# A change to a kernel

A Trainium2 kernel in Tile. Each change is traced through the code before it is run; then its result is given, and at the end why.

## The inputs

From the reference program:

~~~python
D_MODEL = 1024
BATCH = 1
SEQ = 512
DEPTH = 2
CHUNK = 64
Q_BLOCK = 128
PLE_DIM = 256
RMS_EPS = 1e-6
SSM_GROUP_CH = 16
SSM_GROUPS = 16
SSM_WIDTH = SSM_GROUPS * SSM_GROUP_CH
SSM_STATE = 64
FOX_HEADS = 4
FOX_HEAD_DIM = 64
MLA_HEADS = 4
MLA_NOPE_DIM = 64
MLA_ROPE_DIM = 32
MLA_V_DIM = 64
MLA_Q_LORA = 192
MLA_KV_LORA = 128
ROPE_BASE = 10000.0
CHK_HEADS = 4
CHK_HEAD_DIM = 64
LEFT_CHUNKS = 8
REL_CLIP = 256
N_BRANCHES = 4
BRANCH_WIDTH = 256
IN_SIZES = (SSM_WIDTH,
            FOX_HEADS * FOX_HEAD_DIM, FOX_HEADS * FOX_HEAD_DIM, FOX_HEADS * FOX_HEAD_DIM, FOX_HEADS,
            MLA_Q_LORA, MLA_KV_LORA, MLA_ROPE_DIM,
            CHK_HEADS * CHK_HEAD_DIM, CHK_HEADS * CHK_HEAD_DIM, CHK_HEADS * CHK_HEAD_DIM)
D_IN = sum(IN_SIZES)
D_FF = 2816
N_EXPERTS = 8
TOP_K = 2
D_FF_EXPERT = 1408
MOE_BLOCK = 256
N_DENSE = (DEPTH + 1) // 2
N_MOE = DEPTH // 2
kernel_name = "hybrid_streaming_encoder_block"
~~~

## The kernel

This version passes the check below. Parts that the changes do not touch are left out, as marked.

~~~python
# ... lines 1 to 5 stand in the diff
from concourse import mybir
from concourse._compat import with_exitstack
F = mybir.dt.float32
FR = mybir.dt.float32r
BF = mybir.dt.bfloat16
I32 = mybir.dt.int32
AF = mybir.ActivationFunctionType
OP = mybir.AluOpType
AX = mybir.AxisListType
PSUM = bass.MemoryType.PSUM
DRAM = bass.MemoryType.DRAM
D = 1024
S = 512
NT = 4
NK = 8
# ... lines 21 to 23 left out
NE = 8
# ... lines 25 to 33 left out
NX = 6
NR = NE * 192 + NX * 128
@with_exitstack
def trunk(ctx, tc, I, out, dbg=None):
    nc = tc.nc
    act = nc.scalar.activation
    tt = nc.vector.tensor_tensor
    ts = nc.vector.tensor_scalar
    stt = nc.vector.scalar_tensor_tensor
    gts = nc.gpsimd.tensor_scalar
    gtt = nc.gpsimd.tensor_tensor
    mm = nc.tensor.matmul
    def new_pool(name, bufs=1, space=None, side="left"):
        if space is None:
            return tc.tile_pool(name=name, bufs=bufs, side=side, reuse_waits="tile")
        return tc.tile_pool(name=name, bufs=bufs, space=space)
    def pool(name, bufs, space=None):
        return ctx.enter_context(new_pool(name, bufs, space))
    const = pool("const", 1)
    stat = pool("stat", 1)
    wp = pool("wp", 4)
# ... lines 55 to 58 left out
    dr = pool("dr", 1, DRAM)
    def bank_a():
        return pa.tile([128, 512], F, name="a", tag="a")
    def bank_b():
        return pb.tile([128, 512], F, name="b", tag="b")
    X = []
    for t in range(NT):
        X.append(stat.tile([128, D], F, name=f"x{t}"))
# ... lines 67 to 73 stand in the diff
            load_x(t)
    ident = cst[:, 0:128]
    invf = cst[:, 384:385]
    sgn = cst[:, 385:386]
    qa_a, qa_b = cst[:, 386:387], cst[:, 387:388]
    ka_a, ka_b = cst[:, 388:389], cst[:, 389:390]
    iota8 = cst[:, 392:400]
    rev8 = cst[:, 400:408]
# ... lines 82 to 88 stand in the diff
        raw = p.tile([128, slot], F, name="wraw", tag=tag + "raw", bufs=raw_bufs)
        hi = p.tile([128, slot], FR, name="whi", tag=tag + "hi", bufs=bufs)
        lo = p.tile([128, slot], FR, name="wlo", tag=tag + "lo", bufs=bufs)
        r = raw[:, :n]
        if len(src.shape) == 3:
            r = r.rearrange("p (a b) -> p a b", a=src.shape[1])
        nc.sync.dma_start(out=r, in_=src)
        act(hi[:, :n], raw[:, :n], AF.Copy)
        tt(out=lo[:, :n], in0=raw[:, :n], in1=hi[:, :n].bitcast(F), op=OP.subtract)
# ... lines 98 to 105 left out
    def at(w, *i):
        return w[0][i], w[1][i]
    ALL = slice(None)
    def mm3(o, a, b, start, stop):
        mm(o, a[0], b[0], start=start, stop=False)
        mm(o, a[0], b[1], start=False, stop=False)
        mm(o, a[1], b[0], start=False, stop=stop)
    def split(ps, hi, lo, scale=None):
        if scale is None:
            act(hi, ps, AF.Copy)
            tt(out=lo, in0=ps, in1=hi.bitcast(F), op=OP.subtract)
        else:
            act(hi, ps, AF.Copy, scale=scale)
            stt(lo, ps, scale, hi.bitcast(F), op0=OP.mult, op1=OP.subtract)
# ... lines 120 to 124 left out
    def norm_rows(t, gb, xn):
        ss = small.tile([128, 1], F, name="ss", tag="ss", bufs=4)
        act(xn, X[t], AF.Square, accum_out=ss)
        r = rstd_of(ss, 1, D)
        stt(xn, X[t], r[:, 0:1], gb, op0=OP.mult, op1=OP.mult)
    def gain_rows(src, np_):
        gb = np_.tile([128, D], F, name="gb", tag="gb", bufs=1)
        nc.sync.dma_start(out=gb, in_=src.to_broadcast([128, D]))
        return gb
    def to_T(xn, t, hT):
        for h in range(2):
            ps = bank_b()
            for k in range(4):
                nc.tensor.transpose(ps[:, k * 128:(k + 1) * 128],
                                    xn[:, (4 * h + k) * 128:(4 * h + k + 1) * 128], ident)
            p3 = ps.rearrange("p (k q) -> p k q", k=4)
            split(p3, hT[0][:, 4 * h:4 * h + 4, t * 128:(t + 1) * 128],
# ... lines 142 to 160 stand in the diff
        ts(n, th, 1.0 / TWO_PI, MAGIC, op0=OP.mult, op1=OP.add)
        ts(n, n, MAGIC, None, op0=OP.subtract)
        stt(r, n, -C1, th, op0=OP.mult, op1=OP.add)
        stt(r, n, -C2, r, op0=OP.mult, op1=OP.add)
# ... lines 165 to 315 left out
        e1 = p.tile([128, 4, 64], F, name="e1", tag="bz")
# ... lines 317 to 421 left out
        ps = bank_a()
# ... lines 423 to 426 left out
    def rows_k(chunks, nper, width, hT, nk, consume, **kw):
        pss = [bank_a() for _ in range(NT)]
        for k in range(nk):
            if k % nper == 0:
                w = load(chunks(k // nper), [128, min(nper, nk - k), width], **kw)
            for t in range(NT):
                q = slice(t * 128, (t + 1) * 128)
# ... lines 434 to 448 stand in the diff
            tt(out=xs, in0=xs, in1=ps, op=OP.add)
        return f
    def attention(ap, kind, qT, kT, V, vh, yps, a, T):
        for b in range(4):
# ... lines 453 to 461 left out
            src = s
            if kind == "chk":
                sb = ap.tile([128, S], F, name="sb", tag="sb", bufs=2)
                tt(out=sb[:, :n], in0=s[:, :n], in1=T[:, S - n:S], op=OP.add)
                src = sb
# ... lines 467 to 475 left out
            if b % 2:
                act(PT[:, :n], pt[:, :n], AF.Copy)
            else:
                nc.vector.tensor_copy(PT[:, :n], pt[:, :n])
# ... lines 480 to 490 stand in the diff
            yp = ay_stack.enter_context(new_pool("yp"))
            A = [ab.tile([128, S], F, name=f"A{m}") for m in range(NK)]
            bg = ab.tile([128, 4, NK], F, name="bg")
# ... lines 494 to 497 left out
            def gates(bi, dst):
                g = []
                for m in range(NK):
# ... lines 501 to 504 left out
                    t_ = dst(m)
# ... lines 506 to 527 left out
            cqa = ap0.tile([128, S], F, name="cqa")
            cqb = ap0.tile([64, S], F, name="cqb")
            ckv = ap0.tile([128, S], F, name="ckv")
# ... lines 531 to 543 stand in the diff
                    act(jk, TK[:, t, 4:196], AF.Square, accum_out=ss[:, t:t + 1])
                    act(jk[:, :128], TK[:, t, 196:324], AF.Square, accum_out=ss[:, 4 + t:5 + t])
                rq = rstd_of(ss[:, 0:4], 4, 192)
# ... lines 547 to 568 left out
                r2 = tmp.tile([64, S], F, name="r2", tag="u")
# ... lines 570 to 584 left out
                    nc.vector.tensor_copy(kf[:, :, r::32], z)
                p_f = bank_b()
                for t in range(NT):
# ... lines 588 to 593 stand in the diff
            def values(idx):
                V = ap.tile([128, NT, 256], F, name="V", tag="V", bufs=2)
                rows_k(lambda c: I["w_in_v"][l, idx, c], 4, 256, hT, NK,
# ... lines 597 to 618 left out
                def con(dst, sc, c0, c1):
                    def f(ps):
                        for a in range(2):
                            h = 2 * pr + a
                            nc.vector.memset(dst[a][64:96], 0.0)
                            act(dst[a][0:64], ps[64 * a:64 * a + 64], AF.Copy, scale=sc)
                            r = slice(32 * h, 32 * h + 2)
                            ts(dst[a][64:66], cum[r], c0[r], c1[r], op0=OP.mult, op1=OP.add)
                    return f
# ... lines 628 to 647 left out
                        r2 = tmp.tile([64, S], F, name="r2", tag="u")
# ... lines 649 to 697 left out
            mT = hT
            for m in range(NK):
                split(A[m], mT[0][:, m, :], mT[1][:, m, :], scale=0.5)
# ... lines 701 to 786 stand in the diff
        def T3(nm):
            return rt.tile([128, NT, NE], F, name=nm)
        def T2(nm):
            return rt.tile([128, NT], F, name=nm)
        def bt(a):
# ... lines 792 to 800 stand in the diff
        nc.vector.tensor_copy(tk2[:, :, 0], tokid[:, 0:1].to_broadcast([128, NT]))
# ... lines 802 to 818 stand in the diff
        for i in range(2):
            m_ = T2(f"m{i}")
            o_ = T3(f"oh{i}")
            fi = T2(f"fi{i}")
# ... lines 823 to 832 left out
        tt(out=sel, in0=oh[0], in1=oh[1], op=OP.add)
        ps = bank_b()
# ... lines 835 to 843 left out
        pos = pc[:, 0:32].rearrange("p (t e) -> p t e", t=NT)
        cnt = pc[:, 32:40]
        ief = rt.tile([1, 16], F, name="ief")
        iei = rt.tile([1, 16], I32, name="iei")
        nc.vector.tensor_copy(iei[:, 0:8], cnt[0:1])
# ... lines 849 to 881 stand in the diff
        ring += [pair([128, 1024], f"r{i}") for i in range(NRING - 4)]
        raws = [wp.tile([128, 1024], F, name="wraw", tag="wraw", bufs=2) for _ in range(2)]
        raws += [p.tile([128, 1024], F, name=f"raw{i}") for i in range(NRAW - 2)]
        pa_ = [bank_a() for _ in range(4)]
        pd = [bank_b() for _ in range(2)]
        pdb, pub = bank_b(), bank_b()
        heA = [pair([128, NK, 128], f"heA{i}") for i in range(2)]
        heB = [p.tile([128, NK, 64], F, name=f"heB{i}") for i in range(2)]
# ... lines 890 to 894 left out
        for i in (0, 1, 0, 2, 1, 2):
            up_ = not (i in [x[1] for x in SEQ])
            if up_:
                SEQ += [("u", i, k) for k in range(NK)]
# ... lines 899 to 905 stand in the diff
            kind, i, k = SEQ[n % NP]
            e = n // NP
            if kind == "u":
                a = (I["moe_w13a"], i) if i < 2 else (I["moe_w13b"], 0)
                src = a[0][e, a[1], k] if er is None else a[0][bass.ds(er, 1), a[1], k].rearrange("o p f -> p (o f)")
            else:
                f = FCH[i][0] + k * 128
# ... lines 913 to 921 stand in the diff
            n = xg.shape[0]
            per = 512 // n
            for h in range(NK // per):
                for k in range(per):
                    nc.tensor.transpose(banks[h][:, k * n:(k + 1) * n],
                                        xg[:, (per * h + k) * 128:(per * h + k + 1) * 128], ident[0:n, 0:n])
                p3 = banks[h].rearrange("p (k q) -> p k q", k=per)
                if n == 128:
                    split(p3, he[0][:, per * h:per * h + per, :], he[1][:, per * h:per * h + per, :])
                else:
# ... lines 932 to 942 stand in the diff
                cs = [slice(x * fw, (x + 1) * fw) for x in range(2)]
                st = he
                dst = (pa_[2 * (i % 2)][:, :fw], pa_[2 * (i % 2) + 1][:, :fw]) if b == 0 else \
                    (pub[0:64, :fw], pub[64:128, :fw])
                first, last = k == 0, k == NK - 1
            else:
# ... lines 949 to 951 left out
                first, last = i == 0 and k == 0, i == 2 and k == fw // 128 - 1
# ... lines 953 to 967 left out
        def turn(i, b):
            nb = FCH[i][1] // 128
            n, t_, bank, g = ((128, tA, pa_[2 * (i % 2)], gA), (64, tB, pub, gB))[b]
            g = g[i % 2]
            for f in range(nb):
                nc.tensor.transpose(bank[:, f * n:(f + 1) * n], t_[i % 2][0:n, f * 128:(f + 1) * 128], ident[0:n, 0:n])
            p3 = bank[:, :nb * n].rearrange("p (k q) -> p k q", k=nb)
            if b == 0:
                split(p3, g[0][:, 0:nb, :], g[1][:, 0:nb, :])
            else:
# ... lines 978 to 984 stand in the diff
            else:
                yb = p.tile([128, 512], F, name="yb")
# ... lines 987 to 994 stand in the diff
                    n = base + state["cut"] + AHEAD
                    if n < total:
                        cut(n)
                    state["cut"] += 1
# ... lines 999 to 1007 stand in the diff
                    evac(SEQ[j][1], 0)
                done()
            def B(j):
# ... lines 1011 to 1048 left out
            for j in range(4):
# ... lines 1050 to 1053 left out
                    T(2, 1)
                if j == 2 and er is None:
                    tokens(e + 1)
            for j in range(3):
# ... lines 1058 to 1064 stand in the diff
        for t_ in tA + tB:
            nc.gpsimd.memset(t_[:, 0:1], 0.0)
        for t_ in heB + gB:
            nc.gpsimd.memset(t_[:, 0, 0:1], 0.0)
        for pr_ in heA + gA:
            for t_ in pr_:
# ... lines 1071 to 1077 stand in the diff
        token_ids(list(range(1, NE)), pub)
        cv = [nc.values_load(iei[:, e:e + 1], min_val=0, max_val=S) for e in range(NE)]
        tokens(0)
        nx = rt.tile([128, NE], F, name="nx")
        inc = rt.tile([128, NE], F, name="inc")
        ts(nx, cnt, 192.0, None, op0=OP.is_gt)
# ... lines 1084 to 1089 stand in the diff
        ts(c2, c2, 7.0, 64.0, op0=OP.add, op1=OP.mult)
        c1 = rt.tile([128, NE], F, name="c1")
        ts(c1, iota8, -64.0, 896.0, op0=OP.mult, op1=OP.add)
        w1_, w3 = T3("w1_"), T3("w3")
        stt(w3, be(iota8), 128.0, pos, op0=OP.mult, op1=OP.add)
        stt(w1_, pos, 128.0, be(c1), op0=OP.is_ge, op1=OP.mult)
# ... lines 1096 to 1101 stand in the diff
            tt(out=pk, in0=w3, in1=oh[i], op=OP.mult)
# ... lines 1103 to 1117 stand in the diff
        ts(g1, g2, 1.0, None, op0=OP.add)
# ... lines 1119 to 1184 stand in the diff
    o = {}
    C = np.ascontiguousarray
    o["x"] = C(f["x"].reshape(S, D))
# ... lines 1188 to 1191 left out
    wt = np.concatenate(cols, axis=-1)
    o["w_in_T"] = C(wt.reshape(L, 8, 128, 10, 128).transpose(0, 3, 2, 1, 4)).reshape(L, 10, 128, 1024)
    tk = w[..., 1024:1380]
# ... lines 1195 to 1199 left out
    are = st(f["ssm_a_re"]).transpose(0, 2, 3, 1).reshape(L, 128, 8)
# ... lines 1201 to 1222 left out
    parts = [nope[:, :, 0:2].reshape(L, 192, 128), nope[:, :, 2:4].reshape(L, 192, 128)]
# ... lines 1224 to 1226 left out
        parts.append(np.concatenate([a, b], axis=-1))
# ... lines 1228 to 1235 left out
    idx = np.clip(p_ + 384 - j_, -256, 256) + 256
# ... lines 1237 to 1240 left out
    def rows(a):
        return C(a.reshape(L, 4, 2, 128, 2, 512).transpose(0, 4, 1, 3, 2, 5)).reshape(L, 2, 4, 128, 1024)
# ... lines 1243 to 1253 left out
    wb = w13[..., 1024:].reshape(NE, 8, 128, 2, 1, 384)
    o["moe_w13b"] = C(wb.transpose(0, 4, 1, 2, 3, 5)).reshape(NE, 1, 8, 128, 768)
    o["moe_w2"] = f["moe_w2"][0]
# ... lines 1257 to 1263 stand in the diff
    c[:, 256:384] = (i[:, None] < i[None, :])
    c[:, 384] = INV_FREQ[(i % 32) % 16]
    c[:, 385] = np.where((i % 32) < 16, -1.0, 1.0)
# ... lines 1267 to 1269 left out
    c[:, 392:400] = np.arange(8)
    c[:, 400:408] = 8 - np.arange(8)
    c[:, 408:412] = i[:, None] + 128 * np.arange(4)
# ... lines 1273 to 1279 stand in the diff
def kernel(**inputs):
    import concourse.bacc as _bacc
    from concourse.bass_utils import run_bass_kernel_spmd as _run
# ... lines 1283 to 1293 left out
~~~

## The check

Each version is built for the chip and then run in the instruction-level simulator with its race detector on. The run must end, and the outputs must be finite and agree with the reference within bounds. A version can fail by a data race, a semaphore race, a deadlock, NaN or inf, wrong values, a read of memory that it has not written, or a refusal by the build. The simulator fills memory that was never written with NaN and refuses most reads of bytes that still belong to an earlier tile. Tile gives a tile its slot at its first write; tiles of one tag take their slots in the order in which the code first writes them, while other ready work may be reordered; a deadlock over slots is found when the kernel is built.

## Change 1, to the kernel above

~~~diff
--- before.py
+++ after.py
@@ -1,5 +1,6 @@
 import math
 from contextlib import ExitStack
+from types import SimpleNamespace
 import numpy as np
 import concourse.bass as bass
 import concourse.tile as tile
@@ -67,7 +68,7 @@
     def load_x(t):
         nc.sync.dma_start(out=X[t], in_=I["x"][t * 128:(t + 1) * 128, :])
     load_x(0)
-    cst = const.tile([128, 720], F, name="cst")
+    cst = const.tile([128, 787], F, name="cst")
     def load_rest():
         nc.sync.dma_start(out=cst, in_=I["consts"])
         for t in range(1, NT):
@@ -82,7 +83,8 @@
     tokid = cst[:, 408:412]
     ones8 = cst[:, 428:436]
     mhalf = cst[:, 492:500]
-    iota192 = cst[:, 528:720]
+    iota256 = cst[:, 528:784]
+    slots = cst[:, 784:787]
     def load(src, shape, pool=None, bufs=None, raw_bufs=2, slot=1024, tag="w"):
         n = int(np.prod(shape[1:]))
         p = wp if pool is None else pool
@@ -142,19 +144,31 @@
                   hT[1][:, 4 * h:4 * h + 4, t * 128:(t + 1) * 128])
     def hT_tiles(p):
         return (p.tile([128, NK, S], FR, name="hT_hi"), p.tile([128, NK, S], FR, name="hT_lo"))
-    def norm_T(gsrc, hp, rows_out=None, after_gain=None):
-        hT = hT_tiles(hp)
-        with new_pool("norm", side="right") as np_:
-            gb = gain_rows(gsrc, np_)
-            if after_gain is not None:
-                after_gain()
-            for t in range(NT):
-                xn = np_.tile([128, D], F, name="xn", bufs=2)
-                norm_rows(t, gb, xn)
-                if rows_out is not None:
-                    nc.sync.dma_start(out=rows_out[t * 128:(t + 1) * 128, :], in_=xn)
-                to_T(xn, t, hT)
-        return hT
+    def open_norm(gsrc, side, rows_out=None, after_gain=None):
+        n = SimpleNamespace(stack=ExitStack(), np_stack=ExitStack())
+        hp = n.stack.enter_context(new_pool("hp", side=side))
+        np_ = n.np_stack.enter_context(new_pool("norm", side=side))
+        n.hT = hT_tiles(hp)
+        gb = gain_rows(gsrc, np_)
+        if after_gain is not None:
+            after_gain()
+        xns = {}
+        def rows(t):
+            xns[t] = np_.tile([128, D], F, name="xn", bufs=2)
+            norm_rows(t, gb, xns[t])
+            if rows_out is not None:
+                nc.sync.dma_start(out=rows_out[t * 128:(t + 1) * 128, :], in_=xns[t])
+        def turn(t):
+            to_T(xns[t], t, n.hT)
+            if t == NT - 1:
+                n.np_stack.close()
+        n.rows, n.turn = rows, turn
+        return n
+    def start_norm(n):
+        for t in range(NT):
+            n.rows(t)
+            if t < NT - 1:
+                n.turn(t)
     def reduce_angle(p, th, shape):
         n = p.tile(shape, F, name="ra_n", tag="ra_n", bufs=1)
         r = p.tile(shape, F, name="ra_r", tag="ra_r", bufs=1)
@@ -434,15 +448,23 @@
                 mm3(pss[t][:, :width], at(hT, ALL, k, q), at(w, ALL, k % nper, ALL), start=(k == 0), stop=(k == nk - 1))
         for t in range(NT):
             consume(t, pss[t])
-    def rows_t(chunks, nper, width, hT, nk, consume, **kw):
+    def follow(nx, t):
+        nx.rows(t)
+        if t > 0:
+            nx.turn(t - 1)
+    def rows_t(chunks, nper, width, hT, nk, consume, before=None, nx=None, **kw):
         ws = [load(chunks(c), [128, min(nper, nk - c * nper), width], **kw) for c in range((nk + nper - 1) // nper)]
         for t in range(NT):
+            if before is not None:
+                before(t)
             ps = bank_a()
             q = slice(t * 128, (t + 1) * 128)
             for k in range(nk):
                 mm3(ps[:, :width], at(hT, ALL, k, q), at(ws[k // nper], ALL, k % nper, ALL),
                     start=(k == 0), stop=(k == nk - 1))
             consume(t, ps)
+            if nx is not None:
+                follow(nx, t)
     def residual(h):
         def f(t, ps):
             xs = X[t][:, h * 512:(h + 1) * 512]
@@ -480,11 +502,17 @@
             for kb in range(b + 1):
                 mm(yps[64 * a:64 * a + 64, qs], V[:, kb, vh * 64:(vh + 1) * 64], PT[:, kb * 128:(kb + 1) * 128],
                    start=(kb == 0), stop=(kb == b))
-    def mixer(l, first):
+    def mixer(l, N, nxt):
         with ExitStack() as mx_stack:
-            hp = mx_stack.enter_context(new_pool("hp"))
-            hT = norm_T(I["g_mix"][l:l + 1, :], hp, after_gain=load_rest if first else None)
-            if first:
+            mx_stack.enter_context(N.stack)
+            hT = N.hT
+            prep_stack = mx_stack.enter_context(ExitStack())
+            p0 = prep_stack.enter_context(new_pool("tk", side="right"))
+            TK = p0.tile([128, NT, 356], F, name="TK")
+            rows_t(lambda c: I["w_in_tk"][l, c], 2, 356, hT, NK,
+                   lambda t, ps: act(TK[:, t, :], ps[:, :356], AF.Copy),
+                   before=lambda t: N.turn(t) if t == NT - 1 else None, pool=p0, bufs=4, slot=712)
+            if l == 0:
                 setup()
             ay_stack = mx_stack.enter_context(ExitStack())
             ab = ay_stack.enter_context(new_pool("ab"))
@@ -531,13 +559,10 @@
             krot = ap0.tile([64, S], F, name="krot")
             cum = ap0.tile([128, S], F, name="cum")
             with new_pool("prep") as p2:
-                TK = p2.tile([128, NT, 356], F, name="TK")
                 gqk = p2.tile([128, 320], F, name="gqk")
                 nc.sync.dma_start(out=gqk, in_=I["mla_g"][l:l + 1, :].to_broadcast([128, 320]))
                 bf = p2.tile([128, 4], F, name="bf")
                 nc.sync.dma_start(out=bf, in_=I["fox_b_f"][l:l + 1, :].to_broadcast([128, 4]))
-                rows_t(lambda c: I["w_in_tk"][l, c], 2, 356, hT, NK,
-                       lambda t, ps: act(TK[:, t, :], ps[:, :356], AF.Copy), pool=p2, bufs=4, slot=712)
                 ss = small.tile([128, 8], F, name="ss8", tag="ss8")
                 jk = p2.tile([128, 192], F, name="jk")
                 for t in range(NT):
@@ -588,6 +613,7 @@
                     nc.tensor.transpose(p_f[:, t * 128:(t + 1) * 128], kf[:, t, :], ident)
                 nc.vector.tensor_tensor_scan(out=cum, data0=cst[:, 428:429].to_broadcast([128, S]), data1=p_f,
                                              initial=0.0, op0=OP.mult, op1=OP.add)
+            prep_stack.close()
             ap = at_stack.enter_context(new_pool("at"))
             def qk_tile(nm):
                 return ap.tile([128, S], F, name=nm, tag="qk", bufs=8)
@@ -701,86 +727,109 @@
             ay_stack.close()
             with new_pool("wo") as wo:
                 rows_k(lambda c: I["w_o"][l, 0, c], 2, 512, mT, NK, residual(0))
-                rows_t(lambda c: I["w_o"][l, 1, c], 2, 512, mT, NK, residual(1), pool=wo, bufs=4)
-    def ffn(l):
-        with new_pool("hp", side="right") as hp, ExitStack() as fs:
-            hT = norm_T(I["g_ffn"][l:l + 1, :], hp)
-            fp = fs.enter_context(new_pool("ffn"))
-            for half in range(2):
-                G = []
-                for f in range(11):
-                    fi = half * 11 + f
-                    pss = []
-                    for w_ in ("ffn_w1", "ffn_w3"):
+                nx = nxt()
+                rows_t(lambda c: I["w_o"][l, 1, c], 2, 512, mT, NK, residual(1), nx=nx, pool=wo, bufs=4)
+        return nx
+    def ffn(l, N, nxt):
+        hT = N.hT
+        fs, ts_ = ExitStack(), ExitStack()
+        fp = fs.enter_context(new_pool("ffn"))
+        fq = None
+        for half in range(2):
+            G = []
+            for f in range(11):
+                fi = half * 11 + f
+                pss = [bank_a(), bank_a()]
+                wt = [load(I[w_][fi], [128, NK, 128]) for w_ in ("ffn_w1", "ffn_w3")]
+                def up(q):
+                    for w, ps in zip(wt, pss):
+                        for k in range(NK):
+                            mm3(ps[:, q], at(w, ALL, k, ALL), at(hT, ALL, k, q), start=(k == 0), stop=(k == NK - 1))
+                if fi == 0:
+                    up(slice(0, 384))
+                    N.turn(NT - 1)
+                    fq = ts_.enter_context(new_pool("ffq", side="right"))
+                    up(slice(384, 512))
+                else:
+                    up(slice(0, 512))
+                t_ = fq.tile([128, S], F, name="t", tag="t", bufs=2)
+                act(t_, pss[0], AF.Silu)
+                tt(out=t_, in0=t_, in1=pss[1], op=OP.mult)
+                g = (fp.tile([128, S], FR, name="g_hi", bufs=12), fp.tile([128, S], FR, name="g_lo", bufs=12))
+                split(t_, g[0], g[1])
+                G.append(g)
+                if fi == 1:
+                    clear_rows()
+            def dn(ps, f, t, w):
+                q = slice(t * 128, (t + 1) * 128)
+                mm3(ps, at(G[f], ALL, q), at(w, ALL, f % 2, ALL), start=(f == 0), stop=(f == 10))
+            def src(h, f):
+                return I["ffn_w2"][half, h, :, f:f + min(2, 11 - f), :]
+            for h in range(2):
+                if half == 0 or h == 0:
+                    pss = [bank_b() for _ in range(NT)]
+                    for f in range(11):
+                        if f % 2 == 0:
+                            w = load(src(h, f), [128, min(2, 11 - f), 512])
+                        for t in range(NT):
+                            dn(pss[t], f, t, w)
+                    for t in range(NT):
+                        residual(h)(t, pss[t])
+                else:
+                    ws = [load(src(h, f), [128, min(2, 11 - f), 512], pool=fp, bufs=6) for f in range(0, 11, 2)]
+                    ts_.close()
+                    N.stack.close()
+                    nx = nxt()
+                    for t in range(NT):
                         ps = bank_a()
-                        w = load(I[w_][fi], [128, NK, 128])
-                        parts = [slice(0, 384), slice(384, 512)] if fi == 0 else [slice(0, 512)]
-                        for q in parts:
-                            for k in range(NK):
-                                mm3(ps[:, q], at(w, ALL, k, ALL), at(hT, ALL, k, q), start=(k == 0), stop=(k == NK - 1))
-                        pss.append(ps)
-                    t_ = fp.tile([128, S], F, name="t", tag="t", bufs=2)
-                    act(t_, pss[0], AF.Silu)
-                    tt(out=t_, in0=t_, in1=pss[1], op=OP.mult)
-                    g = (fp.tile([128, S], FR, name="g_hi", bufs=12), fp.tile([128, S], FR, name="g_lo", bufs=12))
-                    split(t_, g[0], g[1])
-                    G.append(g)
-                def dn(ps, f, t, w):
-                    q = slice(t * 128, (t + 1) * 128)
-                    mm3(ps, at(G[f], ALL, q), at(w, ALL, f % 2, ALL), start=(f == 0), stop=(f == 10))
-                def src(h, f):
-                    return I["ffn_w2"][half, h, :, f:f + min(2, 11 - f), :]
-                for h in range(2):
-                    if half == 0 or h == 0:
-                        pss = [bank_b() for _ in range(NT)]
                         for f in range(11):
-                            if f % 2 == 0:
-                                w = load(src(h, f), [128, min(2, 11 - f), 512])
-                            for t in range(NT):
-                                dn(pss[t], f, t, w)
-                        for t in range(NT):
-                            residual(h)(t, pss[t])
-                    else:
-                        ws = [load(src(h, f), [128, min(2, 11 - f), 512], pool=fp, bufs=6) for f in range(0, 11, 2)]
-                        for t in range(NT):
-                            ps = bank_b()
-                            for f in range(11):
-                                dn(ps, f, t, ws[f // 2])
-                            residual(h)(t, ps)
-    def ple(l):
-        with new_pool("hp", side="right") as hp, ExitStack() as fs:
-            hT = norm_T(I["g_ple"][l:l + 1, :], hp)
+                            dn(ps, f, t, ws[f // 2])
+                        residual(h)(t, ps)
+                        follow(nx, t)
+        fs.close()
+        return nx
+    def ple(l, N, nxt):
+        with N.stack, ExitStack() as fs:
+            hT = N.hT
+            if N.pre is None:
+                pT = load(I["pT"][l], [128, 2, S])
+                wu = [load(I["ple_w_up"][l, h], [128, 2, 512]) for h in range(2)]
+            else:
+                pT, wu = N.pre
+            N.turn(NT - 1)
             pp = fs.enter_context(new_pool("ple", side="right"))
+            t_first = pp.tile([128, S], F, name="t", tag="t", bufs=3)
             U = pp.tile([128, NT, D], F, name="U")
-            pT = load(I["pT"][l], [128, 2, S])
             for h in range(2):
-                w = load(I["ple_w_up"][l, h], [128, 2, 512])
                 for t in range(NT):
                     q = slice(t * 128, (t + 1) * 128)
                     ps = bank_a()
                     for k in range(2):
-                        mm3(ps, at(pT, ALL, k, q), at(w, ALL, k, ALL), start=(k == 0), stop=(k == 1))
+                        mm3(ps, at(pT, ALL, k, q), at(wu[h], ALL, k, ALL), start=(k == 0), stop=(k == 1))
                     act(U[:, t, h * 512:(h + 1) * 512], ps, AF.Copy, scale=0.5)
             def con(h):
                 def f(t, ps):
-                    t_ = pp.tile([128, S], F, name="t", tag="t", bufs=3)
+                    t_ = t_first if (h, t) == (0, 0) else pp.tile([128, S], F, name="t", tag="t", bufs=3)
                     act(t_, ps, AF.Tanh, scale=0.5)
                     stt(t_, t_, 1.0, U[:, t, h * 512:(h + 1) * 512], op0=OP.add, op1=OP.mult)
                     xs = X[t][:, h * 512:(h + 1) * 512]
                     tt(out=xs, in0=xs, in1=t_, op=OP.add)
                 return f
             rows_k(lambda c: I["ple_w_gate"][l, 0, c], 2, 512, hT, NK, con(0))
-            rows_t(lambda c: I["ple_w_gate"][l, 1, c], 2, 512, hT, NK, con(1), pool=pp, bufs=4)
-    yd = dr.tile([NR, D], F, name="yd")
+            nx = nxt()
+            rows_t(lambda c: I["ple_w_gate"][l, 1, c], 2, 512, hT, NK, con(1), nx=nx, pool=pp, bufs=4)
+        return nx
+    yd = dr.tile([NR + 1, D], F, name="yd")
     def clear_rows():
         with new_pool("zr", side="right") as zp:
             z = zp.tile([128, D], F, name="z0")
             nc.gpsimd.memset(z, 0.0)
             for r in range(NE * 128, NR, 128):
                 nc.sync.dma_start(out=yd[r:r + 128, :], in_=z)
-    def moe(j, l):
-        hd = dr.tile([S, D], F, name="hd")
-        tb = dr.tile([NR, 1], I32, name="tb")
+            nc.sync.dma_start(out=yd[NR:NR + 1, :], in_=z[0:1])
+    hd = dr.tile([S, D], F, name="hd")
+    def moe(j, l, N, nxt):
+        tb = dr.tile([NR + 128, 1], I32, name="tb")
         ie_d = dr.tile([1, 8], I32, name="ie_d")
         stack = ExitStack()
         rt = stack.enter_context(new_pool("rt"))
@@ -792,9 +841,8 @@
             return a.unsqueeze(2).to_broadcast([128, NT, NE])
         def be(a):
             return a.unsqueeze(1).to_broadcast([128, NT, NE])
-        zero = rt.tile([128, NR // 128], I32, name="zero")
+        zero = rt.tile([128, NR // 128 + 1], I32, name="zero")
         nc.gpsimd.memset(zero, 0)
-        nc.sync.dma_start(out=tb.rearrange("(p i) o -> p (i o)", p=128), in_=zero)
         tok_i = rt.tile([128, NT], I32, name="tok_i")
         nc.vector.tensor_copy(tok_i, tokid)
         tk2 = rt.tile([128, NT, 2], BF, name="tk2")
@@ -802,17 +850,15 @@
         tt(out=tk2[:, :, 1], in0=tokid, in1=tokid[:, 0:1].to_broadcast([128, NT]), op=OP.subtract)
         rb = rt.tile([128, NE], F, name="rb")
         nc.sync.dma_start(out=rb, in_=I["moe_b_router"][j:j + 1, :].to_broadcast([128, NE]))
-        with new_pool("hp", side="right") as hp:
-            hT = norm_T(I["g_ffn"][l:l + 1, :], hp, rows_out=hd)
-            w = load(I["moe_w_router"], [128, NK, NE])
-            ps = bank_a()
-            for k in range(NK):
-                mm3(ps[0:8], at(w, ALL, k, ALL), at(hT, ALL, k, ALL), start=(k == 0), stop=(k == NK - 1))
-        lgT = rt.tile([8, S], F, name="lgT")
-        nc.vector.tensor_copy(lgT, ps[0:8])
+        w = load(I["moe_w_router"], [128, NK, NE])
         ps = bank_a()
         for t in range(NT):
-            nc.tensor.transpose(ps[:, t * 8:(t + 1) * 8], lgT[:, t * 128:(t + 1) * 128], ident[0:8, 0:8])
+            if t == NT - 1:
+                N.turn(t)
+            q = slice(t * 128, (t + 1) * 128)
+            for k in range(NK):
+                mm3(ps[:, t * 8:(t + 1) * 8], at(N.hT, ALL, k, q), at(w, ALL, k, ALL), start=(k == 0), stop=(k == NK - 1))
+        N.stack.close()
         L = T3("L")
         tt(out=L, in0=ps[:, 0:32].rearrange("p (t e) -> p t e", t=NT), in1=be(rb), op=OP.add)
         oh, mv = [], []
@@ -849,33 +895,33 @@
         posm = T3("posm")
         stt(posm, sel, -4096.0, pos, op0=OP.mult, op1=OP.add)
         TI = rt.tile([128, NE, 2], I32, name="TI")
+        tif = rt.tile([128, NE, 2], F, name="tif")
         def token_ids(es, ps):
             for e in es:
-                oh_e = rt.tile([128, NT, 192], BF, name="oh_e", tag="oh_e", bufs=2)
+                oh_e = rt.tile([128, NT, 256], BF, name="oh_e", tag="oh_e", bufs=2)
                 for t in range(NT):
-                    ts(oh_e[:, t, :], iota192, posm[:, t, e:e + 1], None, op0=OP.is_equal)
-                for b, (c0, c1) in enumerate(((0, 128), (128, 192))):
+                    ts(oh_e[:, t, :], iota256, posm[:, t, e:e + 1], None, op0=OP.is_equal)
+                for b in range(2):
                     for t in range(NT):
-                        mm(ps[0:c1 - c0, e * 4 + 2 * b:e * 4 + 2 * b + 2], oh_e[:, t, c0:c1], tk2[:, t, :],
+                        mm(ps[:, e * 4 + 2 * b:e * 4 + 2 * b + 2], oh_e[:, t, b * 128:(b + 1) * 128], tk2[:, t, :],
                            start=(t == 0), stop=(t == NT - 1))
-            e0, e1 = es[0], es[-1] + 1
-            for b, n in enumerate((128, 64)):
-                p4 = ps[0:n, e0 * 4:e1 * 4].rearrange("p (e b c) -> p e b c", b=2, c=2)
-                tif = rt.tile([128, NE], F, name="tif", tag="tif", bufs=2)
-                nc.vector.tensor_reduce(out=tif[0:n, e0:e1], in_=p4[:, :, b, :], axis=AX.X, op=OP.add)
-                nc.vector.tensor_copy(TI[0:n, e0:e1, b], tif[0:n, e0:e1])
+            q = slice(es[0], es[-1] + 1)
+            nc.vector.tensor_reduce(out=tif[:, q], in_=ps[:, 0:4 * NE].rearrange("p (e b c) -> p e b c", b=2, c=2)[:, q],
+                                    axis=AX.X, op=OP.add)
+            nc.vector.tensor_copy(TI[:, q], tif[:, q])
         p = stack.enter_context(new_pool("moe"))
-        def gather(n, idx, tag):
-            xg = p.tile([n, D], F, name=tag, tag=tag)
-            nc.gpsimd.indirect_dma_start(out=xg, out_offset=None, in_=hd,
+        def gather(xg, idx, src=hd):
+            nc.gpsimd.indirect_dma_start(out=xg, out_offset=None, in_=src,
                                          in_offset=bass.IndirectOffsetOnAxis(ap=idx, axis=0))
-            return xg
         def gathers(e):
             if e < NE:
-                XG[e] = gather(128, TI[:, e, 0:1], "xa"), gather(64, TI[0:64, e, 1:2], "xb")
+                gather(xa, TI[:, e, 0:1])
+                gather(xb, TI[0:64, e, 1:2])
         def pair(shape, nm):
             return p.tile(shape, FR, name=nm + "_hi"), p.tile(shape, FR, name=nm + "_lo")
-        XG = {}
+        xa = p.tile([128, D], F, name="xa")
+        xb = p.tile([64, D], F, name="xb")
+        ye = p.tile([128, D], F, name="ye")
         NRING, NRAW, AHEAD = 6, 16, 3
         ring = [(wp.tile([128, 1024], FR, name="whi", tag="whi"), wp.tile([128, 1024], FR, name="wlo", tag="wlo"))
                 for _ in range(4)]
@@ -899,7 +945,13 @@
             else:
                 SEQ += [("d", i, f) for f in range(FCH[i][1] // 128)]
         NP = len(SEQ)
+        NW = NE * NP
+        tail = [I["pT"][l], I["ple_w_up"][l, 0], I["ple_w_up"][l, 1]]
+        def at_ring(n):
+            return ring[(n - NW) % NRING]
         def width(n):
+            if n >= NW:
+                return 1024
             kind, i, k = SEQ[n % NP]
             return 2 * FCH[i][1] if kind == "u" else 1024
         def fetch(n, er=None):
@@ -913,9 +965,14 @@
                 src = I["moe_w2"][e, f:f + 128, :] if er is None else \
                     I["moe_w2"][bass.ds(er, 1), f:f + 128, :].rearrange("o p f -> p (o f)")
             nc.sync.dma_start(out=raws[n % NRAW][:, :width(n)], in_=src)
+        def fetch_any(n, er=None):
+            if n < NW:
+                fetch(n, er)
+            else:
+                nc.sync.dma_start(out=raws[n % NRAW], in_=tail[n - NW])
         def cut(n):
             w = width(n)
-            raw, (hi, lo) = raws[n % NRAW], ring[n % NRING]
+            raw, (hi, lo) = raws[n % NRAW], at_ring(n)
             act(hi[:, :w], raw[:, :w], AF.Copy)
             tt(out=lo[:, :w], in0=raw[:, :w], in1=hi[:, :w].bitcast(F), op=OP.subtract)
         def rows_T(xg, he, banks):
@@ -932,11 +989,11 @@
                     act(he, p3, AF.Copy)
         def tokens(e):
             if e < NE:
-                rows_T(XG[e][0], heA[e % 2], (pa_[2], pa_[3]))
-                rows_T(XG[e][1], heB[e % 2], (pa_[1],))
+                rows_T(xa, heA[e % 2], (pa_[2], pa_[3]))
+                rows_T(xb, heB[e % 2], (pa_[1],))
         def piece(n, b, he):
             kind, i, k = SEQ[n % NP]
-            hi, lo = ring[n % NRING]
+            hi, lo = at_ring(n)
             raw = raws[n % NRAW]
             fw = FCH[i][1]
             if kind == "u":
@@ -978,7 +1035,6 @@
                 act(g[:, 0:nb, :], p3, AF.Copy)
         def put(rows, b):
             if b == 0:
-                ye = p.tile([128, D], F, name="ye")
                 act(ye[:, 0:512], pd[0], AF.Copy)
                 nc.vector.tensor_copy(ye[:, 512:1024], pd[1])
                 nc.sync.dma_start(out=rows, in_=ye)
@@ -987,8 +1043,34 @@
                 act(yb, pdb, AF.Copy)
                 for h in range(2):
                     nc.sync.dma_start(out=rows[:, h * 512:(h + 1) * 512], in_=yb[64 * h:64 * h + 64])
-        def expert(e, both, he=None, hb=None, total=NE * NP, base=None, er=None):
+        def combine(m):
+            t, i = m // 2, m % 2
+            yg = (xa, ye)[m % 2]
+            gather(yg, slot[:, i, t:t + 1], yd)
+            stt(X[t], yg, gate[i][:, t:t + 1], X[t], op0=OP.mult, op1=OP.add)
+        def merge(both):
+            parts = []
+            for b in range(2 if both else 1):
+                hi, lo = at_ring(NW - 3 + b)
+                srcs = pd if b == 0 else [pdb]
+                for h, ps in enumerate(srcs):
+                    q = slice(h * 512, (h + 1) * 512)
+                    split(ps, hi[:, q], lo[:, q])
+                parts.append((hi, lo))
+            for t in range(NT):
+                q = slice(t * 128, (t + 1) * 128)
+                for h in range(2):
+                    o = pa_[2 * (t % 2) + h]
+                    ops = [(Sel[:, 0, q], w[:, h * 512:(h + 1) * 512]) for w in parts[0]]
+                    if both:
+                        ops += [(Sel[:, 1 + h, q], w[:, 0:512]) for w in parts[1]]
+                    for n, (s_, w) in enumerate(ops):
+                        mm(o, s_, w, start=(n == 0), stop=(n == len(ops) - 1))
+                    xs = X[t][:, h * 512:(h + 1) * 512]
+                    stt(xs, o, glast[:, t:t + 1], xs, op0=OP.mult, op1=OP.add)
+        def expert(e, both, he=None, hb=None, total=NW + 3, base=None, er=None):
             base = e * NP if base is None else base
+            last = er is None and e == NE - 1
             state = {"a": 0, "b": 0, "cut": 0, "got": 0}
             def done():
                 while state["cut"] < state["a"]:
@@ -999,9 +1081,11 @@
                 while state["got"] < state["b" if both else "a"]:
                     n = base + state["got"] + NRAW
                     if n < total:
-                        fetch(n, er)
+                        fetch_any(n, er)
                     state["got"] += 1
             def A(j):
+                if last and j >= 2 and j % 4 == 2 and j // 4 < 2 * NT:
+                    combine(j // 4)
                 piece(base + j, 0, he)
                 state["a"] = j + 1
                 if SEQ[j][0] == "u" and SEQ[j][2] == NK - 1:
@@ -1058,7 +1142,9 @@
                 A(32 + j)
             for j in range(3):
                 B(32 + j)
-            if both:
+            if last:
+                merge(both)
+            elif both:
                 put(yd[NE * 128 + e * 64:NE * 128 + e * 64 + 64, :], 1)
         for t_ in pa_ + pd + [pdb, pub]:
             nc.vector.memset(t_[:, 0:1], 0.0)
@@ -1071,7 +1157,11 @@
                 nc.gpsimd.memset(t_[:, 0, 0:1].bitcast(F), 0.0)
         token_ids([0], pa_[0])
         gathers(0)
-        for n in range(NRAW):
+        NFIRST = 9
+        for n in range(NFIRST):
+            fetch(n)
+        for n in range(NFIRST, NRAW):
+            nc.gpsimd.memset(raws[n][:, 0:1], 0.0)
             fetch(n)
         for n in range(AHEAD):
             cut(n)
@@ -1084,6 +1174,9 @@
         stt(nx, cnt, 320.0, nx, op0=OP.is_gt, op1=OP.add)
         stt(nx, cnt, 448.0, nx, op0=OP.is_gt, op1=OP.add)
         nc.vector.tensor_tensor_scan(out=inc, data0=ones8, data1=nx, initial=0.0, op0=OP.mult, op1=OP.add)
+        iex = rt.tile([1, 16], I32, name="iex")
+        nc.vector.tensor_copy(iex[:, 8:9], inc[0:1, 7:8])
+        nex = nc.values_load(iex[:, 8:9], min_val=0, max_val=NX)
         c2 = rt.tile([128, NE], F, name="c2")
         tt(out=c2, in0=inc, in1=nx, op=OP.subtract)
         stt(c2, c2, 2.0, iota8, op0=OP.mult, op1=OP.subtract)
@@ -1096,6 +1189,11 @@
         tt(out=w3, in0=w3, in1=w1_, op=OP.add)
         stt(w1_, pos, 192.0, be(c2), op0=OP.is_ge, op1=OP.mult)
         tt(out=w3, in0=w3, in1=w1_, op=OP.add)
+        wl, pl = w3[:, :, NE - 1], pos[:, :, NE - 1]
+        wn = T2("wn")
+        ts(wn, wl, -1.0, float(NR), op0=OP.mult, op1=OP.add)
+        stt(wn, pl, 192.0, wn, op0=OP.is_lt, op1=OP.mult)
+        tt(out=wl, in0=wl, in1=wn, op=OP.add)
         slot = rt.tile([128, 2, NT], I32, name="slot")
         for i in range(2):
             pk = T3(f"pk{i}")
@@ -1103,15 +1201,6 @@
             fi = T2(f"pf{i}")
             nc.vector.tensor_reduce(out=fi, in_=pk, axis=AX.X, op=OP.add)
             nc.vector.tensor_copy(slot[:, i, :], fi)
-        ie = rt.tile([1, 8, NE], F, name="ie")
-        tt(out=ie, in0=inc[0:1].unsqueeze(1).to_broadcast([1, 8, NE]),
-           in1=iota8[0:1].unsqueeze(2).to_broadcast([1, 8, NE]), op=OP.is_le)
-        nc.vector.tensor_reduce(out=ief[:, 0:8], in_=ie, axis=AX.X, op=OP.add)
-        ts(ief[:, 0:8], ief[:, 0:8], 7.0, None, op0=OP.min)
-        nc.vector.tensor_copy(ief[:, 8:9], inc[0:1, 7:8])
-        iex = rt.tile([1, 16], I32, name="iex")
-        nc.vector.tensor_copy(iex[:, 0:9], ief[:, 0:9])
-        nc.sync.dma_start(out=ie_d, in_=iex[:, 0:8])
         g1, g2 = T2("g1"), T2("g2")
         tt(out=g2, in0=mv[1], in1=mv[0], op=OP.subtract)
         act(g2, g2, AF.Exp)
@@ -1119,66 +1208,108 @@
         nc.vector.reciprocal(g1, g1)
         tt(out=g2, in0=g2, in1=g1, op=OP.mult)
         gate = (g1, g2)
-        scs = []
-        for i in range(2):
+        glast = T2("glast")
+        tt(out=glast, in0=oh[0][:, :, NE - 1], in1=g1, op=OP.mult)
+        tt(out=wn, in0=oh[1][:, :, NE - 1], in1=g2, op=OP.mult)
+        tt(out=glast, in0=glast, in1=wn, op=OP.add)
+        vs = rt.tile([128, 3], F, name="vs")
+        ts(vs, slots, cnt[:, NE - 1:NE], 8192.0, op0=OP.is_ge, op1=OP.mult)
+        tt(out=vs[:, 0:1], in0=vs[:, 0:1], in1=tif[:, NE - 1, 0:1], op=OP.add)
+        tt(out=vs[:, 1:3], in0=vs[:, 1:3], in1=tif[:, NE - 1, 1:2].to_broadcast([128, 2]), op=OP.add)
+        ts(vs, vs, 4096.0, None, op0=OP.subtract)
+        Sel = rt.tile([128, 3, S], FR, name="Sel")
+        for b in range(3):
             for t in range(NT):
-                sc = nc.gpsimd.indirect_dma_start(
-                    out=tb, out_offset=bass.IndirectOffsetOnAxis(ap=slot[:, i, t:t + 1], axis=0),
-                    in_=tok_i[:, t:t + 1], in_offset=None)
-                for o in scs:
-                    tc.declare_no_dep(sc.ins, o.ins, reason="slots are distinct")
-                scs.append(sc)
+                ts(Sel[:, b, t * 128:(t + 1) * 128], iota256[:, 0:128], float(t * 128), vs[:, b:b + 1],
+                   op0=OP.add, op1=OP.is_equal)
+        def extras():
+            ief = rt.tile([1, 8], F, name="ief")
+            ie = rt.tile([1, 8, NE], F, name="ie")
+            tt(out=ie, in0=inc[0:1].unsqueeze(1).to_broadcast([1, 8, NE]),
+               in1=iota8[0:1].unsqueeze(2).to_broadcast([1, 8, NE]), op=OP.is_le)
+            nc.vector.tensor_reduce(out=ief, in_=ie, axis=AX.X, op=OP.add)
+            ts(ief, ief, 7.0, None, op0=OP.min)
+            iel = rt.tile([1, 8], I32, name="iel")
+            nc.vector.tensor_copy(iel, ief)
+            nc.sync.dma_start(out=ie_d, in_=iel)
+            nc.sync.dma_start(out=tb.rearrange("(p i) o -> p (i o)", p=128), in_=zero)
+            scs = []
+            for i in range(2):
+                for t in range(NT):
+                    sc = nc.gpsimd.indirect_dma_start(
+                        out=tb, out_offset=bass.IndirectOffsetOnAxis(ap=slot[:, i, t:t + 1], axis=0),
+                        in_=tok_i[:, t:t + 1], in_offset=None)
+                    scs.append(sc)
+            with tc.For_i(0, nex, 1) as it:
+                e1 = rt.tile([1, 1], I32, name="e1")
+                nc.sync.dma_start(out=e1, in_=ie_d[:, bass.ds(it, 1)])
+                er = nc.values_load(e1, engines=[mybir.EngineType.SP], min_val=0, max_val=7)
+                ti = rt.tile([128, 1], I32, name="ti")
+                nc.sync.dma_start(out=ti, in_=tb[bass.ds(it * 128 + NE * 192, 128), :])
+                gather(xa, ti[:, 0:1])
+                rows_T(xa, heA[0], (pa_[2], pa_[3]))
+                for n in range(NRAW):
+                    fetch(n, er)
+                for n in range(AHEAD):
+                    cut(n)
+                expert(0, False, heA[0], total=NP, er=er)
+                put(yd[bass.ds(it * 128 + NE * 192, 128), :], 0)
+            for n in range(NW - NP, NW - NP + NRAW):
+                fetch(n)
+            for n in range(NW - NP, NW - NP + AHEAD):
+                cut(n)
         for e in range(NE):
             gathers(e + 1)
+            if e == NE - 1:
+                with tc.If(nex > 0):
+                    extras()
             with tc.If(cv[e] > 128) as c:
                 expert(e, True, heA[e % 2], heB[e % 2])
             with c.Else():
                 expert(e, False, heA[e % 2])
-            put(yd[e * 128:(e + 1) * 128, :], 0)
-        nex = nc.values_load(iex[:, 8:9], min_val=0, max_val=NX)
-        with tc.For_i(0, nex, 1) as it:
-            e1 = p.tile([1, 1], I32, name="e1")
-            nc.sync.dma_start(out=e1, in_=ie_d[:, bass.ds(it, 1)])
-            er = nc.values_load(e1, engines=[mybir.EngineType.SP], min_val=0, max_val=7)
-            ti = p.tile([128, 1], I32, name="ti")
-            nc.sync.dma_start(out=ti, in_=tb[bass.ds(it * 128 + NE * 192, 128), :])
-            rows_T(gather(128, ti[:, 0:1], "xa"), heA[0], (pa_[2], pa_[3]))
-            for n in range(NRAW):
-                fetch(n, er)
-            for n in range(AHEAD):
-                cut(n)
-            expert(0, False, heA[0], total=NP, er=er)
-            put(yd[bass.ds(it * 128 + NE * 192, 128), :], 0)
-        for i in range(2):
-            for t in range(NT):
-                yg = p.tile([128, D], F, name="yg", tag=("xa", "ye")[t % 2])
-                nc.gpsimd.indirect_dma_start(out=yg, out_offset=None, in_=yd,
-                                             in_offset=bass.IndirectOffsetOnAxis(ap=slot[:, i, t:t + 1], axis=0))
-                stt(X[t], yg, gate[i][:, t:t + 1], X[t], op0=OP.mult, op1=OP.add)
+            if e < NE - 1:
+                put(yd[e * 128:(e + 1) * 128, :], 0)
         stack.close()
+        nx = nxt()
+        r2 = [at_ring(NW + i) for i in range(3)]
+        v2 = [tuple(x.rearrange("p (a b) -> p a b", a=2) for x in w) for w in r2]
+        nx.pre = (v2[0], v2[1:])
+        start_norm(nx)
+        return nx
     def dump(i):
         if dbg is not None:
             for t in range(NT):
                 nc.sync.dma_start(out=dbg[i, t * 128:(t + 1) * 128, :], in_=X[t])
-    def final():
-        with new_pool("fin") as fp:
-            gb = gain_rows(I["g_final"], fp)
-            for t in range(NT):
-                xn = fp.tile([128, D], F, name="xn", bufs=2)
-                norm_rows(t, gb, xn)
-                nc.sync.dma_start(out=out[t * 128:(t + 1) * 128, :], in_=xn)
-    stop = I.get("_stop", 99)
-    n = 0
+    def open_final():
+        n = SimpleNamespace(stack=ExitStack())
+        fp = n.stack.enter_context(new_pool("fin"))
+        gb = gain_rows(I["g_final"], fp)
+        def rows(t):
+            xn = fp.tile([128, D], F, name="xn", bufs=2)
+            norm_rows(t, gb, xn)
+            nc.sync.dma_start(out=out[t * 128:(t + 1) * 128, :], in_=xn)
+        n.rows, n.turn = rows, lambda t: None
+        return n
+    def open_ple(l):
+        n = open_norm(I["g_ple"][l:l + 1, :], "right")
+        n.pre = None
+        return n
+    opens, runs = [], []
     for l in range(LAYERS):
-        for fn in ((lambda: mixer(l, l == 0)), (lambda: ffn(l) if l % 2 == 0 else moe(l // 2, l)), (lambda: ple(l))):
-            if n >= stop:
-                break
-            fn()
-            dump(n)
-            n += 1
-            if n == 1:
-                clear_rows()
-    final()
+        opens.append(lambda l=l: open_norm(I["g_mix"][l:l + 1, :], "left", after_gain=load_rest if l == 0 else None))
+        runs.append(lambda N, nxt, l=l: mixer(l, N, nxt))
+        opens.append(lambda l=l: open_norm(I["g_ffn"][l:l + 1, :], "right", rows_out=hd if l % 2 else None))
+        runs.append(lambda N, nxt, l=l: moe(l // 2, l, N, nxt) if l % 2 else ffn(l, N, nxt))
+        opens.append(lambda l=l: open_ple(l))
+        runs.append(lambda N, nxt, l=l: ple(l, N, nxt))
+    last = min(len(runs), I.get("_stop", 99))
+    opens[last:] = [open_final]
+    N = opens[0]()
+    start_norm(N)
+    for i in range(last):
+        N = runs[i](N, opens[i + 1])
+        dump(i)
+    N.stack.close()
 def layout(inp):
     f = {k: np.asarray(v) for k, v in inp.items()}
     L = LAYERS
@@ -1257,7 +1388,7 @@
     for nm in ("g_mix", "g_ffn", "g_ple"):
         o[nm] = f[nm]
     o["g_final"] = C(f["g_final"].reshape(1, D))
-    c = np.zeros((128, 720), np.float32)
+    c = np.zeros((128, 787), np.float32)
     i = np.arange(128)
     c[:, 0:128] = np.eye(128)
     c[:, 128:256] = (i[None, :] > i[:, None])
@@ -1273,7 +1404,10 @@
     c[:, 412:428] = np.arange(16)
     c[:, 428:492] = 1.0
     c[:, 492:500] = -0.5
-    c[:, 528:720] = np.arange(192) - 4096
+    c[:, 528:784] = np.concatenate([np.arange(192), np.arange(128, 192)]) - 4096
+    c[:, 784] = i
+    c[:, 785] = np.where(i < 64, 128 + i, 4096)
+    c[:, 786] = np.where(i < 64, 4096, 64 + i)
     o["consts"] = c
     return o
 INV_FREQ = np.power(10000.0, -np.arange(0, 32, 2) / 32.0).astype(np.float32)
~~~

### Trace

1. Hunks in order.
 - Import; `cst` grows from 720 to 787 columns; `iota256`, `slots`.
 - `norm_T` becomes `open_norm`/`rows`/`turn`, with pools `hp` and `norm` on a given side.
 - `rows_t` gains `before` and `nx`; `follow`.
 - `mixer`: `TK` and its loads move to a right pool `tk`, held until `prep_stack.close()`.
 - `ffn`: two `bank_a` tiles, pool `ffq`, `clear_rows` at `fi == 1`, next norm in the last half.
 - `ple`: `N.pre`, `t_first`, `wu`. `yd` gets row `NR`; `hd` moves out; `tb` grows by 128 rows.
 - `moe`: router with tokens on partitions; `token_ids` over 256 slots; fixed `xa`, `xb`, `ye`; `at_ring`, `tail`; `combine`, `merge`; `iex` early; slot redirect; `Sel`; `extras` in an `If`.
 - Driver lists; layout constants.

2. Norm order. `follow` gives rows(0), rows(1), turn(0), rows(2), turn(1), rows(3), turn(2). `xn` has `bufs=2`: rows(2) needs the slot of xn 0, whose last reader turn(0) precedes it. turn(3) is left to the consumer: mixer `before` at t = 3, ffn between `up(slice(0, 384))` and `up(slice(384, 512))`, router at t = 3, ple before `pp`. Each reads columns 384..511 only afterwards. Rows(t) reads X[t] after `consume` of half 1, and half 0 was finished earlier. Closed.

3. Do pools close last-in first-out per side? Mixer norm is left, and `tk` is right, so turn(3) closes `norm` on top of the left. In ffn, `norm` closes before `ffq` opens; `zr` opens above `ffq` and closes at once; then `ts_.close()`, `N.stack.close()`, `nxt()`. In ple, the next mixer norm opens left while ple is right. Final `fin` is left and closed last. The order holds in the printed lines.

4. Space at ple of layer 0, where the next mixer norm is now open too. Right: hT 32768, t 6144, U 16384, loads 40960 = 96256. Left: hT 32768, gb 4096, xn 8192 = 45056. wp 40960, X 16384, cst about 3200. Total 201856 of about 212,800, leaving about 11,000 bytes for `small`, `tmp` and whatever `setup` keeps. Those lines are left out, so the total cannot be completed. In moe the visible growth is `Sel` 6144 and `oh_e` 1024, less `lgT` 2048. `tk` holds about 34 KB until `prep_stack.close()`. Space stays an open risk, not a finding.

5. ffn. Each `up` covers both weights; the second start in a bank comes after the first column group is complete, and the Trainium skill's PSUM page says the start flag clears bits, not data. `load` holds two of four slots. The last-half `dn` moves to `bank_a` because `to_T` takes `bank_b`. Fine.

6. Router: `ps[:, t*8:(t+1)*8]` are four complete groups one after another in one bank. Stationary is hT [128,128], moving is w [128,8]; the result is [tokens, 8], as the removed transposes gave. The add reads columns 0..31, all written.

7. Ring. u 8+8, d 4, u 8, d 4, d 3 gives NP = 35, NW = 280. `at_ring(0)` = (-280) mod 6 = 2. The first cuts take rings 2, 3, 4; the rest follow cyclically. For expert 7, base is 245: its last pieces 277..279 use rings 3, 4, 5; tail 280..282 uses rings 0, 1, 2. `cut` tops at 245+34+3 = 282 < 283. `fetch_any` for 280..282 lands in raws 8, 9, 10, and expert 6 reaches at most 210+34+16 = 260. `merge` writes `at_ring(NW-3)` and `at_ring(NW-2)`, rings 3 and 4, after all pieces, so the tail is not overwritten. Closed.

8. Do rings 0..2 survive `stack.close()`? `ring` entries 0..3 are `wp` tiles, so yes. In ple, ring 3 frees the first `whi` slot and rings 0..2 free after the up matmuls, which precede the `rows_k` loads. No slot cycle. The tail DMA writes a [128,1024] view; the stored shape of `pT` and `ple_w_up` is left out. Rings 0 and 1 are now first written inside the `If`. The old mapping `ring[n % NRING]` with cuts 0..2 outside left ring 3 to be first written inside, and dependencies there are Tile's.

9. Does `combine` read unwritten `yd` rows? Expert 7's rows 896..1023 are never put. For e = 7 and pos < 192, `wn` = NR − wl, so wl becomes 2304. Row 2304 is zeroed by `yd[NR:NR + 1, :]`, and `yd` has 2305 rows. Spill rows are written in `extras` before expert 7. Experts 0..6 put before it. Trips j = 2, 6, …, 30 give m = 0..7, every (t, i). The alternation xa/ye is tracked; tokens(7) read `xa` in expert 6.

10. `tb` has 2432 rows = 128·19 and `zero` is [128,19]. Redirected tokens share row 2304, so scatters are no longer distinct; the no-dependency declaration is removed with that, so Tile orders the scatters. Inside one scatter duplicates remain, although the Trainium skill says that indices must be unique within one DMA and that on trn2 a repeated row keeps one writer's data. The loop reads at most rows 1536..2303, so that row is never read.

11. `extras`. It overwrites `xa`, `heA[0]`, rings and raws. Expert 7 uses `heA[1]` and `heB[1]`; raws and rings are refilled with 245..260 and 245..247. `n % NRAW` and `at_ring` agree with expert 7. Inside, base is 0 and `total=NP`, so no tail. The outer `ief` is no longer written, so by the first-write rule it takes no slot before the inner `ief`. A `For_i` inside an `If` is new, with nothing against it in the printed lines.

12. `token_ids`. `iota256` is 0..191 then 128..191, minus 4096, so partitions 64..127 of block 1 repeat slots 128..191. The reduce view [128, e, 2, 2] gives `tif[:, q]`, [128, e, 2]. First call writes columns 0..3 of `pa_[0]`, second 4..31 of `pub`; each reads only its own. `TI[0:64, e, 1:2]` still names slots 128..191.

13. `merge`. `put` shows pdb rows 0..63 as half 0 and rows 64..127 as half 1. `slots` column 1 is 128+i for i < 64, column 2 is 64+i for i ≥ 64, otherwise 4096. An empty slot gives vs = 8192 + 0 − 4096 = 4096 and matches no iota (−4096..−3585). A filled one gives token − 4096, exact in fp32. So `Sel[:, 1 + h]` picks the right half. Padding rows are token 0's finite results, so zero times them stays finite. Tokens of expert 7 past 192 match no slot and arrive by `combine`. `glast` is the right gate. hi and lo pass through the PE into fp32 PSUM; operands are FR by FR. DVE reads one PSUM input. The `pa_` reuse is ordered by Tile.

14. Early values: `iex` is written from `inc` before `values_load`. `vs` reads `tif` entry 7 after the second `token_ids`. `nc.gpsimd.memset(raws[n][:, 0:1], 0.0)` touches SBUF only, before the DMA into the same tile.

15. Weighing. No certain fault was found. The riskiest new access is `combine` gathering `yd` for expert 7's tokens before that expert has finished. It closes on `tt(out=wl, in0=wl, in1=wn, op=OP.add)` with the zeroed row NR. What remains is SBUF space, which cannot be summed, and the loop inside the `If`. The forecast is a pass.

Verdict before the run: it passes the check (chance of passing: 68 in 100).

### Result

The version was refused by the build.

~~~text
ValueError: Not enough space for pool "ffn" with 104 kb per partition, max_allocated=0 in MemoryType.SB. There was 96.4375 kb per partition left
  Pool allocated at kernel.py:736
  line 1425, in kernel: trunk(tc, aps, out)
~~~

## Trying a fix

Pool "ffn" asks for 104 kb; 96.4375 kb is left. Twelve `g_hi` and twelve `g_lo` tiles of 2 kb make 48 kb; the `ws` loads add six hi and six lo tiles of 4 kb and two raw tiles, 56 kb. The change opens "ffn" before `N.turn(NT - 1)`, so `norm` (`gb` 4 kb, two `xn` 8 kb) still stands beside the 32 kb `hT`. Moving `t` to `ffq` saved only 4 kb. Step 4 summed ple, not this point. Opening "ffn" later would not cure it: `nxt()` puts another 44 kb beside it near the end. So the fix takes 8 kb from "ffn" itself. Each half makes only eleven `g` pairs, and a raw tile is free once cut: eleven buffers and one raw buffer give 96 kb.

~~~diff
--- before.py
+++ after.py
@@ -756,5 +756,5 @@
                 act(t_, pss[0], AF.Silu)
                 tt(out=t_, in0=t_, in1=pss[1], op=OP.mult)
-                g = (fp.tile([128, S], FR, name="g_hi", bufs=12), fp.tile([128, S], FR, name="g_lo", bufs=12))
+                g = (fp.tile([128, S], FR, name="g_hi", bufs=11), fp.tile([128, S], FR, name="g_lo", bufs=11))
                 split(t_, g[0], g[1])
                 G.append(g)
@@ -777,5 +777,5 @@
                         residual(h)(t, pss[t])
                 else:
-                    ws = [load(src(h, f), [128, min(2, 11 - f), 512], pool=fp, bufs=6) for f in range(0, 11, 2)]
+                    ws = [load(src(h, f), [128, min(2, 11 - f), 512], pool=fp, bufs=6, raw_bufs=1) for f in range(0, 11, 2)]
                     ts_.close()
                     N.stack.close()
~~~

The pool becomes 44 + 48 + 4 = 96 kb, under 96.4375. The later 44 kb of ple's norm meets the same room, and `hp`, `ffq` and `zr` together take only 40 kb. The second half's first `g` waits for earlier down matmuls and successive raw loads wait for their cuts, both backward waits, so no slot cycle appears. Space in the moe and SSM parts, with left-out tiles, and the loop inside the `If` remain the main risks. Chance of passing: 66 in 100.

The patched version passed the check.

The run confirms that `ffn` now fits and that no second refusal or wait stood behind it; the patched version was not run on a chip. The patch cures the fault and keeps the change. It gives up the spare `g` pair between halves, and each `ws` load after the first now waits for the cut before it. By the count, either edit alone would leave 100 kb, so both are needed.

## Why change 1 failed

The rule that decides the case comes from the message: a pool must fit in the space left when it is opened.

What protected these lines before the change was the `with new_pool("norm", side="right")` block inside `norm_T`. It ended before `ffn` opened, so `ffn`, then 108 KiB with `t` inside it, never stood beside `norm`.

On a chip. The build refuses this version, so no program exists and nothing reaches a chip.

The trace in hindsight. Step 4 picked the wrong place: it summed only ple of layer 0 and left the rest as "an open risk, not a finding". Step 5 then followed the loads and banks of `ffn` to "Fine" without sizing its pool, and step 15 said that space "cannot be summed".

The same items, at the opening of `ffn`, give 106496 for `ffn`, 45056 for `hT`, `gb` and `xn`, 40960 for `wp`, 16384 for `X` and 3148 for `cst`: 212044 of the step's about 212,800 bytes. That leaves about 800 bytes for `small`, `tmp` and everything `setup` keeps, where ple left about 11,000. Taking that same limit, the message implies about 8,500 bytes for what this sum leaves out, padding included.

Step 3 checked that pools close in order, including `norm` closing before `ffq`, but did not ask what the later close of `norm` costs the pool opened before it.

To carry over. When a change opens a pool earlier, keeps it open longer or enlarges it, add up the space in bytes at its own opening and at each pool opening while it stands, counting every tag of each open pool times its buffers.
